# A change to a kernel

A Trainium2 kernel in Tile. Each change is traced through the code before it is run; then its result is given, and at the end why.

## The inputs

From the reference program:

~~~python
D_MODEL = 1024
BATCH = 1
SEQ = 2048
DEPTH = 1
DEC_BATCH = 1
DEC_SEQ = 32
PAST_LEN = 1024
CHUNK = 64
SB_HEADS = 8
SB_HEAD_DIM = 64
SB_WIDTH = SB_HEADS * SB_HEAD_DIM
SB_BLOCK = 128
RW_HEADS = 8
RW_HEAD_DIM = 64
RW_WIDTH = RW_HEADS * RW_HEAD_DIM
DECAY_LORA = 64
AAA_LORA = 64
GATE_LORA = 160
RW_SHIFT_WIDTH = 3 * RW_WIDTH + DECAY_LORA + AAA_LORA + GATE_LORA
PROJ_WIDTH = 3 * SB_WIDTH + RW_SHIFT_WIDTH
FFN_HIDDEN = -(-8 * D_MODEL // (3 * 256)) * 256
RMS_EPS = 1e-6
GN_EPS = 64e-5
DECAY_SCALE = math.exp(-0.5)
kernel_name = 'hybrid_stickbreak_rwkv7_stream_step'
_drawn_inputs = setup_inputs
def setup_inputs(seed: int = 0) -> dict:
    key = jax.random.key(seed)
    ks = jax.random.split(key, 26)
    nrm = lambda i, shape, scale: scale * jax.random.normal(ks[i], shape, jnp.float32)
    L = DEPTH
    return {
        'x_prompt': nrm(0, (BATCH, SEQ, D_MODEL), 1.0),
        'x_sample': nrm(1, (DEC_BATCH, DEC_SEQ, D_MODEL), 1.0),
        'cache_k': nrm(2, (L, DEC_BATCH, PAST_LEN, SB_HEADS, SB_HEAD_DIM), 1.0),
        'cache_v': nrm(3, (L, DEC_BATCH, PAST_LEN, SB_HEADS, SB_HEAD_DIM), 1.0),
        'state_wkv': nrm(4, (L, DEC_BATCH, RW_HEADS, RW_HEAD_DIM, RW_HEAD_DIM), 0.3),
        'state_shift': nrm(5, (L, DEC_BATCH, 1, RW_SHIFT_WIDTH), 1.0),
        'norm_mix_g': 1.0 + nrm(6, (L, D_MODEL), 0.02),
        'w_in': nrm(7, (L, D_MODEL, PROJ_WIDTH), D_MODEL ** -0.5),
        'mu_shift': jax.random.uniform(ks[8], (L, RW_SHIFT_WIDTH), jnp.float32),
        'w0': nrm(9, (L, RW_WIDTH), 0.5),
        'w_decay_up': nrm(10, (L, DECAY_LORA, RW_WIDTH), 0.1 * DECAY_LORA ** -0.5),
        'a0': nrm(11, (L, RW_WIDTH), 0.1),
        'w_aaa_up': nrm(12, (L, AAA_LORA, RW_WIDTH), 0.1 * AAA_LORA ** -0.5),
        'w_gate_up': nrm(13, (L, GATE_LORA, RW_WIDTH), GATE_LORA ** -0.5),
        'k_k': 0.85 + nrm(14, (L, RW_WIDTH), 0.02),
        'k_a': 1.0 + nrm(15, (L, RW_WIDTH), 0.02),
        'r_k': nrm(16, (L, RW_HEADS, RW_HEAD_DIM), 0.1),
        'ln_x_w': 1.0 + nrm(17, (L, RW_WIDTH), 0.02),
        'ln_x_b': nrm(18, (L, RW_WIDTH), 0.02),
        'w_out': nrm(19, (L, D_MODEL, D_MODEL), D_MODEL ** -0.5),
        'norm_ffn_g': 1.0 + nrm(20, (L, D_MODEL), 0.02),
        'w_gate': nrm(21, (L, D_MODEL, FFN_HIDDEN), D_MODEL ** -0.5),
        'w_up': nrm(22, (L, D_MODEL, FFN_HIDDEN), D_MODEL ** -0.5),
        'w_down': nrm(23, (L, FFN_HIDDEN, D_MODEL), FFN_HIDDEN ** -0.5),
        'norm_final_g': 1.0 + nrm(24, (D_MODEL,), 0.02),
    }
def setup_inputs(seed=0):
    import zlib
    import numpy as np
    out = dict(_drawn_inputs(seed))
    spreads = {}
    factors = {'w_decay_up': 5.176,
     'k_k': 64.0,
     'k_a': 2.72,
     'ln_x_w': 8.0,
     'ln_x_b': 8.0,
     'norm_ffn_g': 4.481,
     'norm_final_g': 8.138,
     'cache_k': 3.085}
    for name, (base, spread) in spreads.items():
        noise = np.random.default_rng([zlib.crc32(name.encode()), seed]).standard_normal(out[name].shape)
        drawn = base * np.exp(spread * noise) if base else spread * noise
        out[name] = jnp.asarray(drawn.astype(out[name].dtype))
    for name, factor in factors.items():
        out[name] = (out[name] * factor).astype(out[name].dtype)
    return out
~~~

## The kernel

This version passes the check below. Parts that the changes do not touch are left out, as marked.

~~~python
import math
from contextlib import ExitStack, contextmanager
import concourse.bass as bass
import concourse.tile as tile
from concourse import mybir
from concourse.masks import make_identity
from concourse._compat import with_exitstack
F32 = mybir.dt.float32
F32R = mybir.dt.float32r
AF = mybir.ActivationFunctionType
ALU = mybir.AluOpType
AX = mybir.AxisListType
PSUM = bass.MemoryType.PSUM
DRAM = bass.MemoryType.DRAM
P = 128
# ... lines 16 to 21 left out
H = 8
# ... lines 23 to 27 left out
CH = 64
NCH = TP // CH
MX = 768
# ... lines 31 to 42 left out
def kernel_body(ctx: ExitStack, tc: tile.TileContext, x_prompt, x_sample, cache_k, cache_v,
# ... lines 44 to 49 left out
    PE, ACT, DVE, POOL, SP = nc.tensor, nc.scalar, nc.vector, nc.gpsimd, nc.sync
# ... lines 51 to 72 left out
    const = ctx.enter_context(tc.tile_pool(name="const", bufs=1))
    ident = const.tile([P, P], F32, name="ident")
    make_identity(nc, ident)
    neghalf = const.tile([P, H], F32, name="neghalf")
    POOL.memset(neghalf, -0.5)
# ... lines 78 to 80 left out
    POOL.tensor_copy(identr, ident)
# ... lines 82 to 91 left out
        (eng or DVE).tensor_tensor(lo, src, f32(hi), ALU.subtract)
    def rms_rstd(pool, ss, n, scale):
        r = pool.tile([P, 1], F32, tag="rstd", name="rstd", bufs=6)
        POOL.tensor_scalar(ss[:n], ss[:n], scale, 1e-6, ALU.mult, ALU.add)
        POOL.tensor_tensor(r[:n], ss[:n], neghalf[:n, 0:1], ALU.pow)
        return r
    with tc.tile_pool(name="pa0", bufs=1) as pe, tc.tile_pool(name="pa1", bufs=1) as pa, \
            tc.tile_pool(name="pa2", bufs=2) as pb, tc.tile_pool(name="pa3", bufs=1, side="right") as pr, \
            tc.tile_pool(name="psA", bufs=5, space=PSUM) as psA, \
            tc.tile_pool(name="psT", bufs=3, space=PSUM) as psT:
        def r4(name):
            return pe.tile([P, D], F32, tag="r4", name=name, bufs=2)
        def x4(name):
            return pr.tile([P, D], F32, tag="x", name=name, bufs=4)
        gb = pe.tile([P, D], F32, name="gb")
        xready = {}
        def prep_x(sb, T0, ti, n):
            xt = x4("xt")
            SP.dma_start(xt[:n], xP[T0 + ti * P:T0 + ti * P + n, :] if n == P else xS)
            ss = pb.tile([P, 1], F32, tag="ss", name="ss", bufs=6)
            junk = pe.tile([P, D], mybir.dt.bfloat16, tag="junk", name="junk", bufs=1)
            ACT.activation(junk[:n], xt[:n], AF.Square, accum_out=ss[:n])
            xready[sb, ti] = (xt, rms_rstd(pb, ss, n, 1.0 / D), n)
        def norm_x(sb, ti):
            xt, rstd, n = xready[sb, ti]
            if rstd is not None:
                DVE.scalar_tensor_tensor(xt[:n], xt[:n], rstd[:n], gb[:n], ALU.mult, ALU.mult)
                xready[sb, ti] = (xt, None, n)
            return xt
        for ti in range(2):
            prep_x(0, 0, ti, P)
            if ti == 1:
                SP.dma_start(gb, norm_mix_g.to_broadcast([P, D]))
        rows = r4("prow")[:, 0:P]
        DVE.memset(rows, 0.0)
        R_MU, R_ST, R_W0, R_A0, R_KK, R_KA, R_RK, R_PV, R_VE = 0, 15, 30, 34, 38, 42, 46, 50, 64
        cols = pe.tile([P, P], F32, name="pcols")
        def load_rows():
            SP.dma_start(rows[R_MU:R_MU + 14, :], mu_shift[0, 0:1792].rearrange("(r p) -> r p", p=P))
            SP.dma_start(rows[R_MU + 14:R_MU + 15, 0:32], mu_shift[0:1, 1792:1824])
            SP.dma_start(rows[R_ST:R_ST + 14, :], state_shift[0, 0, 0, 0:1792].rearrange("(r p) -> r p", p=P))
            SP.dma_start(rows[R_ST + 14:R_ST + 15, 0:32], state_shift[0, 0, 0:1, 1792:1824])
            for r0, src in ((R_W0, w0[0]), (R_A0, a0[0]), (R_KK, k_k[0]), (R_KA, k_a[0]),
                            (R_RK, r_k[0].rearrange("h d -> (h d)"))):
                SP.dma_start(rows[r0:r0 + 4, :], src.rearrange("(r p) -> r p", p=P))
        def load_cols():
            pcol = psT.tile([P, 512], F32, tag="tr", name="pcol")
            PE.transpose(pcol[:, 0:P], rows, ident)
            DVE.tensor_copy(cols, pcol[:, 0:P])
        def col(r):
            return cols[:, r:r + 1]
        shp = pa.tile([P, 15], F32, name="shp")
        shs = pa.tile([P, 15], F32, name="shs")
        DVE.memset(shp, 0.0)
        DVE.memset(shs, 0.0)
        prevc = pa.tile([P, 15], F32, name="prevc")
        DVE.memset(prevc, 0.0)
        mneg = pe.tile([P, MX + 2], F32, tag="df", name="mneg")[:, 0:P]
        POOL.memset(mneg, NEG)
        POOL.affine_select(mneg, mneg, [[1, P]], ALU.is_ge, 0.0, base=0, channel_multiplier=-1)
        POOL.tensor_copy(mnegr, mneg)
        for j in range(4):
            POOL.tensor_copy(mnegs[32 * j:32 * j + 32, :], mneg[0:32, 0:32])
        m64 = pe.tile([P, MX], mybir.dt.bfloat16, name="m64")
        mA = pe.tile([P, P], F32, name="mA")
        POOL.memset(mA, 1.0)
        for r in (0, 64):
            POOL.affine_select(mA[r:r + 64, 0:64], mA[r:r + 64, 0:64], [[1, 64]], ALU.is_gt, 0.0,
                               base=0, channel_multiplier=-1)
            POOL.affine_select(mA[r:r + 64, 64:128], mA[r:r + 64, 64:128], [[1, 64]], ALU.is_ge, 0.0,
# ... lines 162 to 172 stand in the diff
        wdec = pe.tile([P, 512], F32R, name="wdec")
        waaa = pe.tile([P, 512], F32R, name="waaa")
        wlow = pe.tile([P, 512], F32R, name="wlow")
        def low_rank_weights():
            for wt, src, r in ((wdec, w_decay_up[0], 0), (waaa, w_aaa_up[0], 64)):
                raw = r4("rawl")
                SP.dma_start(raw[0:64, 0:512], src)
                SP.dma_start(raw[64:128, 0:512], src)
                ACT.copy(wt, raw[:, 0:512])
                DVE.tensor_tensor(wlow[r:r + 64], raw[r:r + 64, 0:512], f32(wt[r:r + 64]), ALU.subtract)
        order = [("dwda", 0, W3 + 1536, P), ("dg", 0, W3 + 1664, P), ("dg2", 0, W3 + 1792, 32)]
        for c in range(4):
            for nm, base in (("k", W3 + 512), ("r", W3), ("q", 0), ("v", W3 + 1024), ("ka", 512), ("va", 1024)):
                order.append((nm, c, base + c * P, P))
        NG = len(order)
        early = [x for x in order if x[0] in ("dwda", "dg", "dg2", "k", "r", "v")]
        tailq = [x for x in order if x[0] in ("q", "ka", "va")]
        lastq = early[:3]
        for c in range(4):
            lastq += early[3 + 3 * c:6 + 3 * c] + tailq[c:c + 1]
        lastq += tailq[4:]
        orders = [order, order, lastq]
        jobs = [(sb, g) for sb in range(3) for g in range(NG)]
        later = []
        loaded, raws = {}, {}
        def load_raw(i):
            if i >= len(jobs):
                return
            _, _, c0, wd = orders[jobs[i][0]][jobs[i][1]]
            raw = pb.tile([P, KT, P], F32, tag="wraw", name="wraw", bufs=2)
            (ACT if i else SP).dma_start(raw[:, :, 0:wd], win[:, c0:c0 + wd].rearrange("(k p) c -> p k c", p=P))
            raws[i] = raw
        def load_w(i):
            if i >= len(jobs):
                return
            wd = orders[jobs[i][0]][jobs[i][1]][3]
            raw = raws.pop(i)
            wh = pb.tile([P, KT, P], F32R, tag="wh", name="wh", bufs=3)
            wl = pb.tile([P, KT, P], F32R, tag="wl", name="wl", bufs=3)
            split(wh[:, :, 0:wd], wl[:, :, 0:wd], raw[:, :, 0:wd], DVE)
            loaded[i] = (wh, wl)
        def defer(n, fn):
            later.append([n, fn])
        def run_deferred(which=None):
            for e in list(later if which is None else which):
                e[0] -= 1
                if e[0] <= 0:
                    later.remove(e)
                    e[1]()
        def superblock(sb, T0, NTILE):
            NP = NTILE * P
            NT = NP + (TS if sb == 0 else 0)
            WT = NP + (CH if sb == 0 else 0)
            NC = WT // CH
            NCP = NP // CH
            tiles = [(i * P, P) for i in range(NTILE)] + ([(NP, TS)] if sb == 0 else [])
            slices = [(0, 256), (256, NT)] if sb != 1 else [(0, 384), (384, NT)]
            ch0 = T0 // CH
            hh = pa.tile([P, KT, MX], F32R, tag="hh", name=f"hh{sb}")
            hl = pa.tile([P, KT, MX], F32R, tag="hl", name=f"hl{sb}")
            todo = list(enumerate(tiles))
            ahead = [2, 3] if sb == 0 else []
            def need(cols_):
                while todo and todo[0][1][0] < cols_:
                    ti, (t0, n) = todo.pop(0)
                    if (sb, ti) not in xready:
                        prep_x(sb, T0, ti, n)
                    xt = norm_x(sb, ti)
                    xready.pop((sb, ti))
                    if ti + 4 < len(tiles):
                        ahead.append(ti + 4)
                    for q in range(2):
                        pt = psT.tile([P, 4, P], F32, tag="tr", name="pt")
                        for k in range(4):
                            kt = 4 * q + k
                            PE.transpose(pt[:, k, 0:n], xt[:n, kt * P:(kt + 1) * P], ident[:n, :n])
# ... lines 249 to 252 left out
                while ahead:
                    ti = ahead.pop(0)
                    if (sb, ti) not in xready and ti in [t[0] for t in todo]:
                        prep_x(sb, T0, ti, tiles[ti][1])
            def tok_major(dst, src, copy):
                for q0 in range(0, len(tiles), 4):
                    pt = psT.tile([P, 4, P], F32, tag="tr", name="ptok")
                    m = min(q0 + 4, NTILE) - q0
                    for ti in range(q0, min(q0 + 4, len(tiles))):
                        t0, n = tiles[ti]
                        PE.transpose(pt[0:n, ti - q0, :], src[:, t0:t0 + n], ident)
# ... lines 264 to 267 left out
            def colgroup(w, wd, evac):
                wh, wl = w
                for si, (s0, s1) in enumerate(slices):
                    need(s1)
                    if sb == 0 and si == 1 and not later:
                        load_cols()
                    ps = psA.tile([P, 512], F32, tag="mm", name="mm")
                    i = 0
                    for a_, b_ in ((wh, hh), (wl, hh), (wh, hl)):
                        for kt in range(KT):
                            PE.matmul(ps[0:wd, 0:s1 - s0], a_[:, kt, 0:wd], b_[:, kt, s0:s1],
                                      start=i == 0, stop=i == 3 * KT - 1)
                            i += 1
                    evac(ps, s0, s1)
            def shift_group(w, ri, wd, dst):
                xp = pe.tile([P, MX + 2], F32, tag="xp", name="xp", bufs=2)
                ACT.copy(xp[0:wd, 0:1], prevc[0:wd, ri:ri + 1])
                def evac(ps, s0, s1):
                    e = min(s1, NP)
                    ACT.copy(xp[0:wd, 1 + s0:1 + e], ps[0:wd, 0:e - s0])
                    if s1 > NP:
                        ACT.copy(xp[0:wd, NP + 2:NP + 2 + TS], ps[0:wd, NP - s0:s1 - s0])
# ... lines 290 to 293 left out
                df = pe.tile([P, MX + 2], F32, tag="df", name="df")
# ... lines 295 to 297 left out
                DVE.scalar_tensor_tensor(dst[0:wd, 0:NP], df[0:wd, 0:NP], mu, xp[0:wd, 1:NP + 1],
                                         ALU.mult, ALU.add)
                if sb == 0:
                    ACT.copy(shs[0:wd, ri:ri + 1], xp[0:wd, NP + 1 + TS:NP + 2 + TS])
                    DVE.scalar_tensor_tensor(dst[0:wd, NP:NT], df[0:wd, NP + 1:NP + 1 + TS], mu,
                                             xp[0:wd, NP + 2:NP + 2 + TS], ALU.mult, ALU.add)
            def c3(t):
                return t[:, 0:WT].rearrange("p (c t) -> p c t", t=CH)
# ... lines 306 to 311 left out
            thst = pe.tile([P, MX], F32R, tag="thst", name="thst")
            dast = pe.tile([P, MX], F32R, tag="dast", name="dast")
            sgt = pe.tile([P, 2, MX], F32R, tag="KB", name="sgt")
            sgh, sgl = sgt[:, 0], sgt[:, 1]
            sg2 = pe.tile([P, 2, MX], F32R, tag="QR", name="sg2")[0:96, 0]
            bon = pa.tile([P, 6, H], F32, tag="bon", name="bon", bufs=2)
            live = {}
            def g_dwda(w, c):
                dwda = pe.tile([P, MX], F32, tag="t_a", name="dwda")
                shift_group(w, 12, P, dwda)
                th = pe.tile([P, MX], F32, tag="t_b", name="th")
                ACT.activation(th[0:64, 0:NT], dwda[0:64, 0:NT], AF.Tanh)
                split(thst[0:64, 0:NT], thst[64:128, 0:NT], th[0:64, 0:NT])
                ACT.copy(dast[64:128, 0:NT], dwda[64:128, 0:NT])
                DVE.tensor_tensor(dast[0:64, 0:NT], dwda[64:128, 0:NT], f32(dast[64:128, 0:NT]), ALU.subtract)
                if sb == 0:
                    low_rank_weights()
            def g_dg(w, c):
                dg = pe.tile([P, MX], F32, tag="av", name="dg")
                shift_group(w, 13, P, dg)
                ACT.activation(dg[:, 0:NT], dg[:, 0:NT], AF.Sigmoid)
                split(sgh[:, 0:NT], sgl[:, 0:NT], dg[:, 0:NT])
            def g_dg2(w, c):
                dg2 = pe.tile([P, MX], F32, tag="kk", name="dg2")
                shift_group(w, 14, 32, dg2)
                ACT.activation(dg2[0:32, 0:NT], dg2[0:32, 0:NT], AF.Sigmoid)
                split(sg2[0:32, 0:NT], sg2[32:64, 0:NT], dg2[0:32, 0:NT])
                ACT.copy(sg2[64:96, 0:NT], f32(sg2[0:32, 0:NT]))
                wgt = pr.tile([P, 2, MX], F32R, tag="hl6", name="wgt", bufs=1).rearrange("p a b -> p (a b)")
                wg = [wgt[:, i * 512:(i + 1) * 512] for i in range(3)]
                raw = r4("rawg")
                SP.dma_start(raw[:, 0:512], w_gate_up[0, 0:P, :])
                for r in (0, 32, 64):
                    SP.dma_start(raw[r:r + 32, 512:1024], w_gate_up[0, P:160, :])
                split(wg[0], wg[1], raw[:, 0:512])
                ACT.copy(wg[2][0:96], raw[0:96, 512:1024])
                DVE.tensor_tensor(wg[2][64:96], raw[64:96, 512:1024], f32(wg[2][64:96]), ALU.subtract)
                def gate():
                    for ti, (t0, n) in enumerate(tiles):
                        ps = psA.tile([P, 512], F32, tag="mm", name="gps")
                        for i, (a_, b_) in enumerate(((sgh, wg[0]), (sgl, wg[0]), (sgh, wg[1]),
                                                      (sg2, wg[2][0:96]))):
                            PE.matmul(ps[0:n], a_[:, t0:t0 + n], b_, start=i == 0, stop=i == 3)
                        gg = x4("gg0")
                        ACT.copy(gg[0:n, 0:512], ps[0:n])
                        tk = T0 + t0 if n == P else TP
                        SP.dma_start(g_d[tk:tk + n], gg[0:n, 0:512])
                defer(2, gate)
            def g_k(w, c):
                cs0 = c * P
                kr = pe.tile([P, MX], F32, tag="kr", name="kr")
                live["kr"] = kr
                shift_group(w, 4 + c, P, kr)
                def stage1():
                    sg = pe.tile([P, MX], F32, tag="t_a", name="sg")
                    av = pe.tile([P, MX], F32, tag="av", name="av")
                    for (s0, s1) in slices:
                        both = [(psA.tile([P, 512], F32, tag="mm", name="lora"), *x) for x in
                                ((wdec, thst, sg, R_W0, 0), (waaa, dast, av, R_A0, 64))]
                        for ps, wt, st, dst, r0, r in both:
                            PE.matmul(ps[:, 0:s1 - s0], wt[:, cs0:cs0 + P], st[:, s0:s1], start=True, stop=False)
                        for ps, wt, st, dst, r0, r in both:
                            PE.matmul(ps[:, 0:s1 - s0], wlow[r:r + 64, cs0:cs0 + P], st[r:r + 64, s0:s1],
                                      start=False, stop=True)
                        for ps, wt, st, dst, r0, r in both:
                            ACT.activation(dst[:, s0:s1], ps[:, 0:s1 - s0], AF.Sigmoid, bias=col(r0 + c))
                    if sb == 0:
                        for t in (kr, sg, av):
                            POOL.memset(t[:, NT:WT], 0.0)
                    cs = pe.tile([P, MX], F32, tag="t_b", name="cs")
                    DVE.tensor_tensor_scan(cs[:, 0:WT], m64[:, 0:WT], sg[:, 0:WT], 0.0, ALU.mult, ALU.add)
                    tmp = pe.tile([P, MX], F32, tag="t_a", name="tmp")
                    ACT.activation(tmp[:, 0:WT], kr[:, 0:WT], AF.Square, scale=col(R_KK + c))
                    defer(1, lambda: stage2(av, cs, tmp))
                def stage2(av, cs, tmp):
                    E65 = pe.tile([P, 12, 65], F32, tag="E65", name="E65")
                    Em = pe.tile([P, MX], F32, tag="Em", name="Em")
                    POOL.memset(E65[:, :, 0:1], 1.0)
                    ACT.activation(E65[:, 0:NC, 1:65], c3(cs), AF.Exp, scale=-DS)
                    ACT.activation(Em[:, 0:WT], cs[:, 0:WT], AF.Exp, scale=DS)
                    for e in range(2):
# ... lines 393 to 412 stand in the diff
                    POOL.tensor_tensor(QR[:, 0:NC, 64:128], c3(rr), E65[:, 0:NC, 1:65], ALU.mult)
                    POOL.tensor_tensor(kk[:, 0:WT], kk[:, 0:WT], av[:, 0:WT], ALU.mult)
                    POOL.tensor_tensor(KB[:, 0:NC, 64:128], c3(kk), c3(Em), ALU.mult)
                    DVE.tensor_scalar(av[:, 0:WT], av[:, 0:WT], -1.0, col(R_KA + c), ALU.add, ALU.mult)
                    DVE.scalar_tensor_tensor(kr[:, 0:WT], av[:, 0:WT], 1.0, kr[:, 0:WT], ALU.add, ALU.mult)
                    POOL.tensor_tensor(KB[:, 0:NC, 0:64], c3(kr), c3(Em), ALU.mult)
                    DVE.scalar_tensor_tensor(rr[:, 0:WT], rr[:, 0:WT], col(R_RK + c), kr[:, 0:WT],
                                             ALU.mult, ALU.mult)
                    chunk_dst(lambda a, m: QR_d[a:a + m, c].rearrange("j p t -> p j t"), 0, NC,
                              lambda o, m: QR[:, o:o + m, :])
                    defer(3, lambda: scores(rr, KB, QR))
                def scores(rr, KB, QR):
                    psb = psT.tile([P, 512], F32, tag="tr", name="psb")
                    for ti, (t0, n) in enumerate(tiles):
                        PE.matmul(psb[0:n, 2 * ti:2 * ti + 2], rr[:, t0:t0 + n], bones2, start=True, stop=True)
                    ACT.copy(bon[:, 0:NTILE, 2 * c:2 * c + 2],
                                    psb[:, 0:2 * NTILE].rearrange("p (t h) -> p t h", h=2))
                    if sb == 0:
                        ACT.copy(bon[0:TS, NTILE, 2 * c:2 * c + 2], psb[0:TS, 2 * NTILE:2 * NTILE + 2])
                    for j0 in range(0, NC, 4):
                        nj = min(4, NC - j0)
                        pt = psT.tile([P, 4, P], F32, tag="tr", name="ptk")
                        for j in range(nj):
                            PE.transpose(pt[:, j, :], KB[:, j0 + j, :], ident)
                        kbt = pe.tile([P, 4, P], F32, tag="kbt", name="kbt", bufs=2)
                        ACT.copy(kbt[:, 0:nj, :], pt[:, 0:nj, :])
                        chunk_dst(lambda a, m: KBt_d[a:a + m, :, cs0:cs0 + P].rearrange("j p n -> p j n"), j0, nj,
                                  lambda o, m: kbt[:, o:o + m, :])
                        a4 = r4("a4").rearrange("p (j e t) -> p j e t", j=4, e=2)
                        pss = [psA.tile([P, 4, P], F32, tag="mm", name=f"a4ps{e}") for e in range(2)]
                        for j in range(nj):
                            for e, ps in enumerate(pss):
                                PE.matmul(ps[:, j, :], KB[64 * e:64 * e + 64, j0 + j, :],
                                          QR[64 * e:64 * e + 64, j0 + j, :], start=True, stop=True)
                        for e, ps in enumerate(pss):
                            DVE.tensor_tensor(a4[:, 0:nj, e, :], ps[:, 0:nj, :],
                                              mA.unsqueeze(1).to_broadcast([P, nj, P]), ALU.mult)
                        chunk_dst(lambda a, m: A4_d[a:a + m, :, 2 * c:2 * c + 2, :].rearrange("j p h t -> p j h t"),
                                  j0, nj, lambda o, m: a4[:, o:o + m])
                    if c % 2 == 1:
                        inverse(c)
                defer(1, stage1)
            def g_r(w, c):
                rr = pe.tile([P, MX], F32, tag="rr", name="rr")
                live["rr"] = rr
                shift_group(w, c, P, rr)
                if sb == 0:
                    POOL.memset(rr[:, NT:WT], 0.0)
            def inverse(c):
                hs = 2 * c - 2
                At = pr.tile([P, 32, 32], F32, tag="At", name="At")
                Ti = pr.tile([P, 32, 32], F32, tag="Ti", name="Ti")
                blocks = [(ch0, NCP, 0), (ch0, NCP, 1)] + ([(NCH, 1, 0)] if sb == 0 else [])
                n = 0
                for (jb, nj, d_) in blocks:
                    for h_ in range(4):
                        SP.dma_start(At[n + h_:n + 4 * nj:4], A4_d[jb:jb + nj, 64 + 32 * d_:96 + 32 * d_, hs + h_,
                                                                   32 * d_:32 * d_ + 32])
                    n += 4 * nj
                POOL.memset(Ti[0:n], 0.0)
                POOL.memset(Ti[0:n].rearrange("p a b -> p (a b)")[:, 0:1024:33], 1.0)
                def part(i0, i1):
                    for i in range(i0, i1):
                        m = 31 - i
                        t2 = pr.tile([P, 256], F32, tag="t2", name="t2")
                        tv = t2[0:n, 0:m * (i + 1)].rearrange("p (a b) -> p a b", b=i + 1)
                        DVE.tensor_tensor(tv, At[0:n, i, i + 1:32].unsqueeze(2).to_broadcast([n, m, i + 1]),
                                          Ti[0:n, i, 0:i + 1].unsqueeze(1).to_broadcast([n, m, i + 1]), ALU.mult)
                        DVE.tensor_tensor(Ti[0:n, i + 1:32, 0:i + 1], Ti[0:n, i + 1:32, 0:i + 1], tv, ALU.subtract)
                    if i1 == 31:
# ... lines 483 to 491 left out
                for k, (i0, i1) in enumerate((i, min(i + w_, 31)) for i in range(0, 31, w_)):
                    defer(k + 1, lambda i0=i0, i1=i1: part(i0, i1))
            def g_v(w, c):
                cs0 = c * P
                vx = pr.tile([P, MX], F32, tag="qf", name="vx", bufs=2)
# ... lines 497 to 505 left out
                defer(1, fin)
                if c == 3:
                    defer(4 if sb == 2 else 5, outputs)
                    if sb == 2:
                        defer(2, last_rows)
            def outputs():
                ln = x4("ln")
                SP.dma_start(ln[:, 0:512], ln_x_w.to_broadcast([P, 512]))
                SP.dma_start(ln[:, 512:1024], ln_x_b.to_broadcast([P, 512]))
                lnw, lnb = ln[:, 0:512], ln[:, 512:1024]
                def load(ti, t0, n):
# ... lines 517 to 520 left out
                    defer(1, lambda: work(t, ti, tk, n))
                def work(t, ti, tk, n):
                    gg, vv = t[0:n, 0:512], t[0:n, 512:1024]
                    v3 = vv.rearrange("p (h d) -> p h d", d=HD)
                    DVE.tensor_tensor(v3, v3, bon[0:n, ti, :].unsqueeze(2).to_broadcast([n, H, HD]), ALU.mult)
                    DVE.tensor_tensor(vv, vv, lnb[0:n], ALU.add)
                    POOL.tensor_tensor(vv, vv, gg, ALU.mult)
                    DVE.tensor_tensor(gg, gg, lnw[0:n], ALU.mult)
                    defer(1, lambda: store(t, tk, n))
# ... lines 530 to 532 left out
                for ti, (t0, n) in enumerate(tiles):
                    defer(ti + 1, lambda ti=ti, t0=t0, n=n: load(ti, t0, n))
            def g_qk(w, c, dst, keep):
                qf = pr.tile([P, MX], F32, tag="qf", name="qf", bufs=2)
                qhl = pr.tile([P, 2, MX], F32R, tag="hl6", name="qhl", bufs=1)
                qh, ql = qhl[:, 0], qhl[:, 1]
                def evac(ps, s0, s1):
                    ACT.copy(qf[:, s0:s1], ps[:, 0:s1 - s0])
                    ACT.copy(qh[:, s0:s1], ps[:, 0:s1 - s0])
                    DVE.tensor_tensor(ql[:, s0:s1], ps[:, 0:s1 - s0], f32(qh[:, s0:s1]), ALU.subtract)
# ... lines 543 to 551 left out
            def g_ka(w, c):
# ... lines 553 to 560 left out
                defer(1, fin)
            def g_va(w, c):
                vq = pr.tile([P, MX], F32, tag="qf", name="vq", bufs=2)
                def evac(ps, s0, s1):
                    ACT.copy(vq[:, s0:s1], ps[:, 0:s1 - s0])
                colgroup(w, P, evac)
                dv = pr.tile([P, 2, MX], F32, tag="hl6", name="dv", bufs=1)[:, 0]
# ... lines 568 to 576 left out
                def fin():
# ... lines 578 to 585 left out
                    for q0 in range(0, NTILE, 4):
                        pt = psT.tile([P, 4, P], F32, tag="tr", name="pdv")
                        m = min(q0 + 4, NTILE) - q0
                        for i in range(m):
                            PE.transpose(pt[:, i, :], dv[:, (q0 + i) * P:(q0 + i + 1) * P], ident)
                        vs = r4("vs").bitcast(F32R).rearrange("p (j h e) -> p j h e", j=4, h=2)
# ... lines 592 to 595 left out
                defer(1, fin)
# ... lines 597 to 610 left out
        def last_rows():
            for sh, dst in ((shp, prompt_shift), (shs, sample_shift)):
                pt = psT.tile([P, 512], F32, tag="tr", name="ptsh")
                PE.transpose(pt[0:15, 0:P], sh, ident)
# ... lines 615 to 654 left out
    def wo_rows(psum, w, ops, xt, n, dst):
        mh, ml = ops
        ps = psum.tile([P, 512], F32, tag="mo", name="mo")
        for j, (a_, b_) in enumerate(((mh, w[0]), (mh, w[1]), (ml, w[0]))):
            for kt in range(KT):
                PE.matmul(ps[0:n], a_[:, kt, 0:n], b_[:, kt, :], start=j + kt == 0, stop=j == 2 and kt == KT - 1)
            yield 1.7
        DVE.tensor_tensor(dst, ps[0:n], xt[:n], ALU.add)
    with tc.tile_pool(reuse_waits="tile", name="bp", bufs=6) as bp, \
            tc.tile_pool(reuse_waits="tile", name="bk", bufs=6) as bk, \
            tc.tile_pool(reuse_waits="tile", name="bq", bufs=3) as bq, \
            tc.tile_pool(reuse_waits="tile", name="br", bufs=2) as br, \
            tc.tile_pool(reuse_waits="tile", name="psZ", bufs=3, space=PSUM) as psZ, \
            tc.tile_pool(reuse_waits="tile", name="psW", bufs=2, space=PSUM) as psW, \
            tc.tile_pool(reuse_waits="tile", name="psO", bufs=1, space=PSUM) as psO, \
            tc.tile_pool(reuse_waits="tile", name="psR", bufs=1, space=PSUM) as psR, \
            tc.tile_pool(reuse_waits="tile", name="psX", bufs=1, space=PSUM) as psX:
        NB, LAG, LAG2, LOOK, RW = 12, 4, 2, 8, PAST + TS + 1
        def stick(z, R, n, before):
            ACT.activation(R[:, 0:n], z[:, 0:n], AF.Sigmoid, scale=-0.125)
            rv = R[:, 0:n][:, ::-1]
            DVE.tensor_tensor_scan(rv, rv, z[:, 0:n], before, ALU.mult, ALU.bypass)
        def s_stick(z, R, b, k0, n):
# ... lines 678 to 680 left out
            DVE.tensor_tensor_scan(rv, rv, rv, R[:, k0 + n:k0 + n + 1], ALU.mult, ALU.bypass)
            POOL.tensor_tensor(b[:, 0:n], b[:, 0:n], R[:, k0 + 1:k0 + n + 1], ALU.mult)
# ... lines 683 to 705 left out
        def scores(h, qg, kc, j):
# ... lines 707 to 710 left out
            PE.matmul(z[:, 0:n], state[h, qg][:, 0, js], k[:, 0:n], start=True, stop=False)
            PE.matmul(z[:, 0:n], state[h, qg][:, 1, js], k[:, 0:n], start=False, stop=kc != qg)
            if kc == qg:
                PE.matmul(z[:, n - P:n], identr, mnegr, start=False, stop=True)
# ... lines 715 to 717 left out
        def turn(h, qg, kc, kb):
            j0 = kb if kc == qg else 0
            pt = psW.tile([P, 512], F32, tag="wt", name="wt")
            for j in range(j0, 4):
                PE.transpose(pt[:, j * P:(j + 1) * P], state[h, qg, kc, j][:, kb * P:(kb + 1) * P], ident)
# ... lines 723 to 727 left out
        def values(h, qg, kc, kb):
# ... lines 729 to 731 left out
            if kc == qg and kb == 0:
                state[h, qg, "o"] = psO.tile([P, 512], F32, tag="av", name="av")
            av = state[h, qg, "o"]
            PE.matmul(av[:, c0:], v[:, kb, :], wh[:, c0:], start=kc == qg and kb == 0, stop=False)
            PE.matmul(av[:, c0:], v[:, kb, :], wl[:, c0:], start=False, stop=kc == 0 and kb == 3)
            if kc == 0 and kb == 3:
                ob = bq.tile([64, 512], F32, tag="ob", name="ob", bufs=1)
                oT = bq.tile([64, 512], F32, tag="oT", name="oT", bufs=2)
                for j in range(4):
                    ACT.activation(ob[:, j * P:(j + 1) * P], av[64:128, j * P:(j + 1) * P], AF.Identity,
                                   bias=state[h, "ve"][:, 4 * qg + j:4 * qg + j + 1])
                DVE.tensor_tensor(oT, av[0:64, :], ob, ALU.add)
                SP.dma_start(mixT_d[h * HD:(h + 1) * HD, qg * 512:(qg + 1) * 512], oT)
        def s_scores(kc, e):
# ... lines 746 to 750 left out
            elif e == 0:
# ... lines 752 to 754 left out
                for c in range(4):
                    pt = psW.tile([P, 512], F32, tag="wt", name="ckt")
                    for j in range(4):
                        PE.transpose(pt[:, j * P:(j + 1) * P], ck[:, j, c * P:(c + 1) * P], ident)
# ... lines 759 to 762 left out
            if kc == 2:
                PE.matmul(z[:, 0:n], ident, mnegs, start=True, stop=False)
            for c in range(4):
                rhs = kTs[64 * e:64 * e + 64, c, :] if kc == 2 else state["kT", kc][64 * e:64 * e + 64, c, :]
                PE.matmul(z[32 * c:32 * c + 32, 0:n], qTs[64 * e:64 * e + 64, c, :], rhs,
# ... lines 768 to 771 left out
        def s_turn(kc, e):
            n = TS if kc == 2 else 512
            pt = psW.tile([P, 512], F32, tag="wt", name="wts")
            for k0 in range(0, n, P):
                m = min(P, n)
                PE.transpose(pt[0:m, k0:k0 + P], state["b", kc, e][:, k0:k0 + m], ident)
# ... lines 778 to 781 left out
        def s_values(kc, e):
            n = TS if kc == 2 else 512
            if kc == 2 and e == 0:
                av = psO.tile([P, 512], F32, tag="av", name="avs")
                state["o"] = av
                PE.matmul(av[0:64, 0:H * TS], vTs[:, 0:HD], zr.to_broadcast([TS, H * TS]), start=True, stop=False)
            av, wT = state["o"], state["w", kc, e]
            for k0 in range(0, n, P):
                m = min(P, n)
                for c in range(4):
                    h = 2 * c + e
                    vv = vTs[:, h * HD:(h + 1) * HD] if kc == 2 else state["ck", kc][:, k0 // P, h * HD:(h + 1) * HD]
                    PE.matmul(av[0:64, h * TS:(h + 1) * TS], vv, wT[0:m, k0 + 32 * c:k0 + 32 * c + 32],
                              start=False, stop=kc == 0 and k0 == 384 and e == 1 and c == 3)
            if kc == 0 and e == 1:
                os_ = bq.tile([64, 512], F32, tag="oT", name="os", bufs=2)
                ACT.copy(os_[:, 0:256], av[0:64, 0:256])
# ... lines 799 to 844 left out
        def normalise(Yt, t0, n):
# ... lines 846 to 850 left out
            st = br.tile([P, 2, H], F32, tag="lnst", name="lnst")
            DVE.tensor_reduce(st[0:n, 0], y3, AX.X, ALU.add)
            DVE.scalar_tensor_tensor(y3, st[0:n, 0].unsqueeze(2).to_broadcast([n, H, HD]), -1.0 / HD, y3,
                                     ALU.mult, ALU.add)
# ... lines 855 to 857 left out
            DVE.tensor_reduce(st[0:n, 1], sq[0:n].rearrange("p (h d) -> p h d", d=HD), AX.X, ALU.add)
            POOL.tensor_scalar(st[0:n, 1], st[0:n, 1], 1.0 / HD, 64e-5, ALU.mult, ALU.add)
            POOL.tensor_tensor(st[0:n, 1], st[0:n, 1], neghalf[0:n], ALU.pow)
            yield
            DVE.tensor_tensor(y3, y3, st[0:n, 1].unsqueeze(2).to_broadcast([n, H, HD]), ALU.mult)
            eng = DVE if t0 == TP - P else POOL
            eng.tensor_tensor(Yt[0:n], Yt[0:n], gl[0:n], ALU.mult)
            eng.tensor_tensor(Yt[0:n], Yt[0:n], ge[0:n], ALU.add)
# ... lines 866 to 868 left out
            for c in range(4):
                PE.transpose(pt[:, c, 0:n], Yt[0:n, c * P:(c + 1) * P], ident[0:n, 0:n])
# ... lines 871 to 875 left out
        def recurrence():
            up_ = slice(64, 128)
            def final_state(S, dst):
                pt = psR.tile([P, 512], F32, tag="rw", name="sft")
                for h in range(H):
                    PE.transpose(pt[0:64, h * 64:(h + 1) * 64], S[up_, h * 64:(h + 1) * 64], ident[up_, up_])
# ... lines 882 to 911 left out
            def merge1(c):
# ... lines 913 to 917 left out
                for h in range(H):
                    PE.matmul(mp[96:128, h * 32:(h + 1) * 32], AB[64:96, h, 32:64], T1[64:96, h, :],
# ... lines 920 to 922 left out
            def merge2(c):
# ... lines 924 to 927 left out
                for h in range(H):
                    PE.matmul(xp_[64:96, h * 32:(h + 1) * 32], M[96:128, h, :], TTt[96:128, h, 32:64],
# ... lines 930 to 938 left out
            sv_ = br.tile([64, H, 64], F32, tag="Us", name="s0")
            SP.dma_start(sv_, state_wkv[0, 0].rearrange("h v n -> v h n"))
            pt = psR.tile([P, 512], F32, tag="rw", name="s0t")
            for h in range(H):
                PE.transpose(pt[0:64, h * 64:(h + 1) * 64], sv_[:, h, :], ident[0:64, 0:64])
# ... lines 944 to 951 left out
            for ci, ch in enumerate(seq):
# ... lines 953 to 956 left out
                for h, hs in heads:
                    PE.matmul(up[up_, hs], QA[:, h, 0:64], VST[:, hs], start=True, stop=True)
# ... lines 959 to 966 left out
                for h, hs in heads:
                    PE.matmul(sp_[up_, hs], TTt[up_, h, :], Us[up_, hs], start=True, stop=True)
# ... lines 969 to 975 left out
                for h, hs in heads:
                    PE.matmul(np_[up_, hs], KBt[:, hs], VS[:, hs], start=True, stop=True)
# ... lines 978 to 981 left out
                DVE.tensor_tensor(Sn[up_], np_[up_], VST[up_], ALU.add)
                s3 = Sn[up_].rearrange("p (h v) -> p h v", h=H)
                DVE.tensor_tensor(s3, s3, PC[up_, ch, :].unsqueeze(2).to_broadcast([64, H, 64]), ALU.mult)
# ... lines 985 to 988 left out
                for h, hs in heads:
                    PE.matmul(yp[e:e + 64, hs], QA[:, h, 64:128], VST[:, hs], start=h == 0, stop=False)
                for h, hs in heads:
                    PE.matmul(yp[e:e + 64, hs], AB[up_, h, 64:128], VS[up_, hs], start=False, stop=h == H - 1)
# ... lines 993 to 1042 left out
    with tc.tile_pool(reuse_waits="tile", name="c1", bufs=1) as cp, tc.tile_pool(reuse_waits="tile", name="psM", bufs=6, space=PSUM) as psM, \
            tc.tile_pool(reuse_waits="tile", name="psC", bufs=2, space=PSUM) as psT:
# ... lines 1045 to 1051 left out
        def to_columns(nm, o, m, src):
            pt = psT.tile([P, 4, P], F32, tag="tr", name="pt")
            for k in range(4):
                PE.transpose(pt[:, k, 0:m], src[:, k * P:(k + 1) * P], ident[:m, :m])
# ... lines 1056 to 1077 left out
        with tc.tile_pool(reuse_waits="tile", name="co", bufs=2) as co:
            gb = co.tile([P, D], F32, name="gb", bufs=1)
            SP.dma_start(gb, norm_ffn_g.to_broadcast([P, D]))
# ... lines 1081 to 1088 left out
            for at, (t0, n, i, dhs) in enumerate(tiles):
# ... lines 1090 to 1101 left out
                if i is not None:
                    xt = row2("h2")
                    rstd = row_stats(x1s[0, i][:n], n, xt)
                    DVE.scalar_tensor_tensor(xt[:n], x1s[0, i][:n], rstd[:n], gb[:n], ALU.mult, ALU.mult)
# ... lines 1106 to 1109 left out
        with tc.tile_pool(reuse_waits="tile", name="cw", bufs=5, side="right") as cw, \
                tc.tile_pool(reuse_waits="tile", name="cf", bufs=2) as cf:
# ... lines 1112 to 1122 left out
            def prepare(g, c):
# ... lines 1124 to 1127 left out
                for r, t in ((ra, t0 + o), (rb, t0 + half + o)):
                    SP.dma_start(r[:m], x1_d[t:t + m])
                    rstd = row_stats(r[:m], m, rc)
                    DVE.scalar_tensor_tensor(r[:m], r[:m], rstd[:m], gains["g"][:m], ALU.mult, ALU.mult)
# ... lines 1132 to 1148 left out
            def weights(j):
# ... lines 1150 to 1160 left out
                s1 = s("s1", a21, a22, ALU.add)
                yield halves(a11, DVE)
                s2 = s("s2", s1, a11, ALU.subtract)
                yield halves(s2, DVE)
                yield halves(s1, POOL)
                yield halves(s("s3", a11, a21, ALU.subtract), POOL)
                yield halves(a12, POOL)
                yield halves(s("s4", a12, s2, ALU.subtract), POOL)
                yield halves(a22, POOL)
            def hidden(g, j):
# ... lines 1171 to 1173 left out
                def product(nm):
                    ps = psM.tile([P, 512], F32, tag="mo", name="p" + nm)[:, 0:n]
                    (wh, wl), (bh, bl) = next(left), bops[nm]
                    i = 0
                    for a_, b_ in ((wh, bh), (wl, bh), (wh, bl)):
                        for k in range(4):
                            PE.matmul(ps, a_[:, k, :], b_[:, k, 0:n], start=i == 0, stop=i == 11)
                            i += 1
                    return ps
                def halve(cs, gate, up):
                    ACT.activation(gate, gate, AF.Silu)
                    DVE.tensor_tensor(up, up, gate, ALU.mult)
# ... lines 1186 to 1188 left out
                DVE.tensor_tensor(u2, product("t2"), q1, ALU.add)
                yield
                p5 = product("t1")
                DVE.tensor_tensor(u4, p5, u2, ALU.add)
                yield
                DVE.tensor_tensor(u3, product("t3"), u2, ALU.add)
                DVE.tensor_tensor(u2, p5, u3, ALU.add)
                yield
                c11 = product("b21")
                DVE.tensor_tensor(c11, c11, q1, ALU.add)
# ... lines 1199 to 1206 left out
                DVE.tensor_tensor(c12, c12, u4, ALU.add)
                halve(slice(n, 2 * n), u2, c12)
                yield
                DVE.tensor_tensor(u3, product("t4"), u3, ALU.add)
                halve(slice(0, n), u3, c11)
            def down(g, js):
                last = js[-1] == NJ - 1
                for i, (t0, n) in enumerate(row_tiles(g)):
                    x1 = x1s[g, i]
                    for dh in range(2):
                        ds_ = slice(dh * 512, dh * 512 + 512)
                        ps = psM.tile([P, 512], F32, tag="mo", name="dn")
                        k = 0
                        for j in js:
                            hh, hl, wh, wl = hid[g, j]
                            for a_, b_ in ((hh, wh), (hl, wh), (hh, wl)):
                                PE.matmul(ps[0:n], a_[:, i * P:i * P + n], b_[:, ds_],
                                          start=k == 0, stop=k == 3 * len(js) - 1)
                                k += 1
                        DVE.tensor_tensor(x1[:n, ds_], x1[:n, ds_], ps[0:n], ALU.add)
                    if last:
                        yt = row2("yt")
                        rstd = row_stats(x1[:n], n, yt)
                        DVE.scalar_tensor_tensor(yt[:n], x1[:n], rstd[:n], gains["g"][:n], ALU.mult, ALU.mult)
# ... lines 1231 to 1239 left out
            gain(norm_ffn_g.to_broadcast([P, D]))
            for g in range(len(groups)):
                more = g + 1 < len(groups)
                for j in range(NJ):
# ... lines 1244 to 1254 left out
                    if more and j == 1 and g:
                        gain(norm_ffn_g.to_broadcast([P, D]))
                    if more and j in (4, 8, 12):
                        prepare(g + 1, j // 4 - 1)
                    if more and j == 15:
                        gain(norm_final_g.unsqueeze(0).to_broadcast([P, D]))
# ... lines 1261 to 1285 left out
~~~

## The check

Each version is built for the chip and then run in the instruction-level simulator with its race detector on. The run must end, and the outputs must be finite and agree with the reference within bounds. A version can fail by a data race, a semaphore race, a deadlock, NaN or inf, wrong values, a read of memory that it has not written, or a refusal by the build. The simulator fills memory that was never written with NaN and refuses most reads of bytes that still belong to an earlier tile. Tile gives a tile its slot at its first write; tiles of one tag take their slots in the order in which the code first writes them, while other ready work may be reordered; a deadlock over slots is found when the kernel is built. The race detector takes semaphore waits and drains, with what follows from them, as order. Queue order serves between TensorE's matmuls and transposes, except in the row-tile case below; on another engine it does not order a compute instruction's write after an earlier compute instruction's read, whatever the distance. It also counts as data races, when nothing orders them, two engines on one PSUM bank and 32-partition quadrant, reads included; two matmuls from different row tiles of one tiling mode into one bank and quadrant; and two Pool instructions in which different Q7 cores both read or both write the same 16 partitions, the cores being counted from each operand's start partition. A wait on an engine's compute instruction covers its earlier compute instructions. Most reads of SBUF or PSUM bytes last written under another tensor's name are refused, padding included.

## Change 1, to the kernel above

~~~diff
--- before.py
+++ after.py
@@ -162,11 +162,18 @@
                                base=0, channel_multiplier=-1)
         DVE.memset(m64, 1.0)
         DVE.memset(m64.rearrange("p (c t) -> p c t", t=CH)[:, :, 0:1], 0.0)
-        bones = pe.tile([P, P], F32, name="bones")
-        DVE.memset(bones, 0.0)
-        DVE.memset(bones[0:64, 0:64], 1.0)
-        DVE.memset(bones[64:128, 64:128], 1.0)
-        bones2 = pe.tile([P, 2], F32, name="bones2")
+        selh = pe.tile([12, P], F32, name="selh")
+        POOL.memset(selh, 1.0)
+        bones2 = pe.tile([P, 8], F32, name="bones2")
+        bones2, selt = bones2[:, 0:2], bones2[0:12, 2:8]
+        sel = r4("sel")[0:12]
+        blk, odd = sel[:, 0:12].rearrange("r (t e) -> r t e", e=2), sel[:, 16:18]
+        POOL.memset(blk, 1.0)
+        POOL.affine_select(blk, blk, [[-2, 6], [-1, 2]], ALU.is_equal, 0.0, base=0, channel_multiplier=1)
+        DVE.tensor_reduce(selt, blk, AX.X, ALU.add)
+        DVE.tensor_reduce(odd, blk.rearrange("r t e -> r e t"), AX.X, ALU.add)
+        s2 = selh.rearrange("r (e c) -> r e c", e=2)
+        DVE.tensor_tensor(s2, s2, odd.unsqueeze(2).to_broadcast([12, 2, 64]), ALU.mult)
         DVE.memset(bones2, 0.0)
         DVE.memset(bones2[0:64, 0:1], 1.0)
         DVE.memset(bones2[64:128, 1:2], 1.0)
@@ -393,20 +400,33 @@
                         POOL.tensor_copy(PC[64:128, ch0:ch0 + NCP, 2 * c + e], E65[64 * e:64 * e + 64, 0:NCP, 64])
                         if sb == 0:
                             POOL.tensor_copy(PC[64:128, NCH:NCH + 1, 2 * c + e], E65[64 * e:64 * e + 64, NCP:NC, 64])
-                    nrm = pe.tile([P, MX], F32, tag="t_b", name="nrm")
+                    nt = (WT + P - 1) // P
+                    ps = psT.tile([P, 512], F32, tag="tr", name="nps")
+                    st = pe.tile([P, MX], F32, tag="t_b", name="st")[:, 0:12]
+                    if WT < 6 * P:
+                        POOL.memset(st, 1.0)
+                    for ti in range(nt):
+                        n = min(P, WT - ti * P)
+                        PE.matmul(ps[0:n, 2 * ti:2 * ti + 2], tmp[:, ti * P:ti * P + n], bones2, start=True, stop=True)
+                    DVE.tensor_scalar_max(st[:, 0:2 * (WT // P)], ps[:, 0:2 * (WT // P)], 1e-24)
+                    if WT % P:
+                        DVE.tensor_scalar_max(st[0:WT % P, 2 * nt - 2:2 * nt], ps[0:WT % P, 2 * nt - 2:2 * nt], 1e-24)
+                    POOL.tensor_tensor(st, st, neghalf[:, 0:1].to_broadcast([P, 12]), ALU.pow)
+                    defer(1, lambda: stage3(av, E65, Em, st))
+                def stage3(av, E65, Em, st):
+                    rr = live["rr"]
+                    kk = pe.tile([P, MX], F32, tag="kk", name="kk")
+                    pn = psT.tile([P, 512], F32, tag="tr", name="pn")
+                    PE.transpose(pn[0:12, 0:P], st, ident)
+                    rn = pe.tile([P, MX], F32, tag="t_b", name="rn")[0:12]
+                    DVE.tensor_tensor(rn.rearrange("r (t n) -> r t n", n=P), pn[0:12, 0:P].unsqueeze(1).to_broadcast([12, 6, P]),
+                                      selt.unsqueeze(2).to_broadcast([12, 6, P]), ALU.mult)
                     for s0 in range(0, WT, 512):
                         s1 = min(s0 + 512, WT)
-                        ps = psA.tile([P, 512], F32, tag="mm", name="nps")
-                        PE.matmul(ps[:, 0:s1 - s0], bones, tmp[:, s0:s1], start=True, stop=True)
-                        ACT.activation(nrm[:, s0:s1], ps[:, 0:s1 - s0], AF.Sqrt)
-                    POOL.tensor_scalar_max(nrm[:, 0:WT], nrm[:, 0:WT], 1e-12)
-                    DVE.reciprocal(nrm[:, 0:WT], nrm[:, 0:WT])
-                    defer(1, lambda: stage3(av, E65, Em, nrm))
-                def stage3(av, E65, Em, nrm):
-                    rr = live["rr"]
-                    kk = pe.tile([P, MX], F32, tag="kk", name="kk")
-                    DVE.scalar_tensor_tensor(kk[:, 0:WT], kr[:, 0:WT], col(R_KK + c), nrm[:, 0:WT],
-                                             ALU.mult, ALU.mult)
+                        ps = psA.tile([P, 512], F32, tag="mm", name="nbc")
+                        PE.matmul(ps[:, 0:s1 - s0], selh, rn[:, s0:s1], start=True, stop=True)
+                        DVE.scalar_tensor_tensor(kk[:, s0:s1], kr[:, s0:s1], col(R_KK + c), ps[:, 0:s1 - s0],
+                                                 ALU.mult, ALU.mult)
                     KB = pe.tile([P, 12, P], F32, tag="KB", name="KB")
                     QR = pe.tile([P, 12, P], F32, tag="QR", name="QR")
                     POOL.tensor_tensor(QR[:, 0:NC, 0:64], c3(kk), E65[:, 0:NC, 0:64], ALU.mult)
~~~

### Trace

1. The diff, in order.
 - Constants: `bones` [P,P] goes. `selh` [12,P] arrives, `bones2` grows from 2 to 8 columns and is split into `bones2` (0:2) and `selt` (rows 0:12, columns 2:8). A new `r4` tile `sel` holds `blk` (columns 0:12) and `odd` (16:18). Pool memset and select, DVE reduces and one DVE product follow.
 - stage2: `nrm` [P,MX] (tag `t_b`) becomes `st` [P,12] in the same tag. `nps` moves from `psA` to `psT`. Sqrt, max and reciprocal become max with 1e-24 and a Pool `pow`.
 - stage3: transpose to `pn` (`psT`), `rn` (tag `t_b`), a K=12 matmul into `nbc` (`psA`), and DVE reads that bank to form `kk`.

2. Selector values. `affine_select(blk, blk, [[-2, 6], [-1, 2]], ALU.is_equal, 0.0, base=0, channel_multiplier=1)` evaluates r - 2t - e. The neighbouring mask calls keep the input where the comparison holds. So blk[r,t,e] is 1 only for r = 2t+e: row 0 gives (0,0), row 5 gives (2,1), row 11 gives (5,1). Reducing e gives selt[r,t] = (r//2 == t), shape [12,6]. Reducing t through `"r t e -> r e t"` gives odd[r,e] = (r%2 == e), shape [12,2]. `selh` becomes 1 on columns 64e to 64e+63 of rows with parity e. Every output shape matches.

3. Does a later memset wipe `selt`? `DVE.memset(bones2, 0.0)` uses the rebound name, columns 0:2 only, so columns 2:8 survive. The rows 12 to 127 of columns 2:8 are never written; the only reader, `selt`, stops at row 12. `scores` reads `bones2` as a [P,2] moving operand with a row of 8, all written.

4. Does `sel` upset the `r4` ring of two? `rows` is written first by its memset and `sel` second, so both slots are taken at setup. The next printed writers are the `rawl` tiles in `g_dwda`. `sel`'s last reader is the `s2` product, which depends only on setup work, so its slot comes free. `rows` is last needed by `load_cols`, called inside a column group at `si == 1`. If that call also recurs in the `dg` group, `rows` stays held, and the two `rawl` tiles then follow each other through the other slot, as `sel` and they can do here. The first `load_cols` precedes `low_rank_weights` in code. Neither reading makes a wait of `sel` on a `rawl` tile.

5. Space. `bones` at 512 bytes per partition leaves and `selh` at 512 arrives, since fewer partitions still reserve the row. `bones2` goes from 8 to 32 bytes, within one 32-byte unit. No growth.

6. Sizes of the superblocks. The slices and MX = 768 fit NTILE of 5, 6, 5 (16 tiles in total). For sb 0, NP = 640, NT = 672, WT = 704, NC = 11. For sb 1, WT = 768; for sb 2, WT = 640. The calls are left out, but the code handles any such multiple of 64.

7. stage2 by hand, sb 0: nt = 6. Trips 0 to 4 write ps[0:128, 2ti:2ti+2]; trip 5 has n = 64 and writes ps[0:64, 10:12] from tmp[:, 640:704]. Are those tmp columns written? `kr[:, NT:WT]` is zeroed by Pool in stage1 and the Square covers 0:WT, so they are. The product tmp.T @ bones2 is the per-token sum of squares for each of the two heads. Each matmul is its own group with start; as the Trainium skill's PSUM page states, start clears bits of the bank and not data, so the earlier pairs remain.

8. Is all of `st` written before the `pow` reads it? sb 0: memset of all 12 columns, max over 0:10, then rows 0:64 of 10:12; the rest keeps 1.0. sb 1: no memset, max over 0:12, no remainder. sb 2: memset, max over 0:10, nothing else. Complete in all three. The reads of `ps` touch only written partitions.

9. Arithmetic: max(ss, 1e-24)^-0.5 equals 1/max(sqrt(ss), 1e-12). Zero tokens give 1e12, finite, and meet kr = 0. The Pool `pow` is SBUF only, with `neghalf` written at the top on all 128 partitions; the same operator is used in `rms_rstd`. PSUM is read only by DVE here, so Pool's lack of a PSUM port is not touched. All new Pool operands start at partition 0, so their cores keep to their own partitions.

10. Tag `t_b`, one slot: `cs`, then `st`, then `rn`. `cs` is last read by the two Exp activations, ahead of `st`'s first write in code. `st` is last read by `PE.transpose(pn[0:12, 0:P], st, ident)`, and `rn`'s first write reads `pn`, after that transpose. So no cycle arises. The next `cs` belongs to the next `g_k`'s stage1, three groups or more later, with stage3 two deferrals behind stage1; the `nrm` tile spanned the same interval.

11. `psT` pressure: three slots for `tr`. `nps` is drained by one or two DVE reads in the same function, `pn` by one DVE read. Neither stays open across a deferral, and no `tr` tile needs another before its own release in the printed code.

12. stage3 by hand. pn[2t+e, n] is the reciprocal norm of token 128t+n, head e. `rn` viewed as [12,6,128] takes pn[r,n]*selt[r,t], so row r is nonzero only in block r//2; all 768 columns are written. The DVE product has one PSUM input and one SBUF input. `nbc` sums selh[r,m]*rn[r,col]: for m in 64e..64e+63 and col in block t only r = 2t+e survives. Segments are 0:512, then 512:704, 512:768 or 512:640, each within one bank. Contraction is 12 on both operands, both starting at partition 0, and one matmul fills each bank, so no second row tile enters it.

13. `kk[:, s0:s1]` multiplies `kr`, the k_k column and one PSUM operand. The segments cover 0:WT exactly, and WT is all that later lines read. Tile orders PE against DVE on the bank. The `bones` name has no remaining printed reader.

14. Weighing: the riskiest new access is the partial `st`, whose unwritten columns would put NaN through the transpose; `if WT < 6 * P: POOL.memset(st, 1.0)` closes it. The lesser uncertainties are the is_equal select over a two-dimensional pattern and unseen users of `bones`. The forecast is that the version passes.

Verdict before the run: it passes the check (chance of passing: 87 in 100).

### Result

The version passed the check.

## Why change 1 passed

A near version read memory that it had not written, or went out of bounds:

~~~text
RuntimeError: Attempt to read data for sbuf tensor st_6893 (id: 805) accessed memory that's potentially conflicting with
  - cs_6793 (line 388, id: 790)
~~~

From that version to this one:

~~~diff
--- before.py
+++ after.py
@@ -404,5 +404,5 @@
                     ps = psT.tile([P, 512], F32, tag="tr", name="nps")
                     st = pe.tile([P, MX], F32, tag="t_b", name="st")[:, 0:12]
-                    if WT % P:
+                    if WT < 6 * P:
                         POOL.memset(st, 1.0)
                     for ti in range(nt):
~~~

The rule comes from the check as described and from the message: most reads of bytes that still belong to an earlier tile are refused. `st`, `cs` and `rn` share tag `t_b`, and `POOL.tensor_tensor(st, st, neghalf[:, 0:1].to_broadcast([P, 12]), ALU.pow)` always reads 12 columns; the transpose does too. The max writes only `2 * (WT // P)` columns, plus part rows when `WT % P` is nonzero.

With WT = 704, columns 0:10 and rows 0:64 of 10:12 are written. With 768 all 12 are. With 640 only 0:10 are, and `WT % P` is 0, so the near version's `if WT % P:` skipped the memset and columns 10:12 still held `cs`. Its message names exactly that pair, `st_6893` against `cs_6793`; the reading instruction is not named and is likely the `pow`, the first reader. `if WT < 6 * P:` covers 640 and 704 alike.

The rest holds by the code: `selt` outlives `DVE.memset(bones2, 0.0)`, since that name then means columns 0:2; `selt` leaves row r of `rn` nonzero only in block r//2, so `selh` picks one row per token and head. max(ss, 1e-24)^-0.5 equals the old reciprocal of max(sqrt(ss), 1e-12).

On a chip. No chip run of this version is shown, and a pass in the simulator leaves that open.

The trace in hindsight. The forecast was right, and step 8 decided it: it checked the writes to `st` for WT of 704, 768 and 640, and found the memset needed at 640, the case in which the near version failed. One clause of step 14 is false: the columns of `st` left unwritten hold bytes of `cs`, so by the message their read is refused, likely already at the `pow`; they would not put NaN through the transpose. 

Step 6 rested on a guess: the 5, 6, 5 split is not printed, and 4, 6, 6 also fits the 768 limit. The near version's failure shows that some superblock has WT below 768 and divisible by 128. Step 4 left open whether `load_cols` recurs; the printed condition `not later` lets it, and the pass settles that no build deadlock followed. Step 14's doubts about the select and unseen `bones` readers are settled for the simulator.

To carry over. When a fixed-width read replaces a read sized by the loop, on a tile in a reused tag, list the columns and rows written for every trip size, including a short size that is an exact multiple of the block, and check that the fill's condition covers each.
